# A change to a kernel

A Trainium2 kernel in raw Bass for eight cores. Each change is traced through the code before it is run; then its result is given, and at the end why.

## The inputs

From the reference program:

~~~python
D_MODEL = 1024
BATCH = 8
SEQ = 2048
DEPTH = 2
HEAD_DIM = 64
POOL_GROUPS = 4
POOL_WINDOWS = (2, 4, 8, 16)
POOL_GROUP_DIM = 128
POOL_WIDTH = POOL_GROUPS * POOL_GROUP_DIM
DIFF_HEADS = 4
DIFF_QK = DIFF_HEADS * 2 * HEAD_DIM
DIFF_V_DIM = 2 * HEAD_DIM
DIFF_V = DIFF_HEADS * DIFF_V_DIM
FOX_HEADS = 8
FOX_QK = FOX_HEADS * HEAD_DIM
FOX_V = FOX_HEADS * HEAD_DIM
N_BRANCH = 3
BRANCH_WIDTH = 512
ROT_DIM = HEAD_DIM // 4
ROPE_THETA = 500000.0
Q_BLOCK = 128
PLE_DIM = 256
N_GROUPS = 4
EXPERTS_PER_GROUP = 4
N_EXPERTS = N_GROUPS * EXPERTS_PER_GROUP
TOP_K = 2
D_EXPERT = 256
RMS_EPS = 1e-6
IN_SPLITS = (POOL_WIDTH, DIFF_QK, DIFF_QK, DIFF_V, FOX_QK, FOX_QK, FOX_V, FOX_HEADS, N_BRANCH * D_MODEL)
IN_WIDTH = sum(IN_SPLITS)
def setup_inputs(seed: int = 0) -> dict:
    key = jax.random.key(seed)
    ks = jax.random.split(key, 32)
    f32 = jnp.float32
    L, D = DEPTH, D_MODEL
    def nrm(k, shape, scale):
        return jax.random.normal(k, shape, f32) * scale
    def gain(k, shape):
        return 1.0 + 0.05 * jax.random.normal(k, shape, f32)
    return {
        "x": nrm(ks[0], (BATCH, SEQ, D), 1.0),
        "p": nrm(ks[1], (L, BATCH, SEQ, PLE_DIM), 1.0),
        "positions": jnp.broadcast_to(jnp.arange(SEQ, dtype=jnp.int32), (BATCH, SEQ)),
        "attn_norm_g": gain(ks[2], (L, D)),
        "w_in": nrm(ks[3], (L, D, IN_WIDTH), D ** -0.5),
        "pool_w": nrm(ks[4], (L, POOL_GROUPS, POOL_GROUP_DIM, POOL_GROUP_DIM), POOL_GROUP_DIM ** -0.5),
        "pool_scale": gain(ks[5], (L, POOL_WIDTH)),
        "diff_qn_g": gain(ks[6], (L, HEAD_DIM)),
        "diff_kn_g": gain(ks[7], (L, HEAD_DIM)),
        "diff_lambda": nrm(ks[8], (L, 4, HEAD_DIM), 0.1),
        "diff_subln_g": gain(ks[9], (L, DIFF_V_DIM)),
        "fox_qn_g": gain(ks[10], (L, HEAD_DIM)),
        "fox_kn_g": gain(ks[11], (L, HEAD_DIM)),
        "fox_forget_b": 2.0 + 0.1 * jax.random.normal(ks[12], (L, FOX_HEADS), f32),
        "w_branch": nrm(ks[13], (L, N_BRANCH, BRANCH_WIDTH, D), BRANCH_WIDTH ** -0.5),
        "w_out": nrm(ks[14], (L, D, D), D ** -0.5),
        "ffn_norm_g": gain(ks[15], (L, D)),
        "w_route_group": nrm(ks[16], (L, D, N_GROUPS), D ** -0.5),
        "b_route_group": nrm(ks[17], (L, N_GROUPS), 0.01),
        "w_route_expert": nrm(ks[18], (L, D, N_EXPERTS), D ** -0.5),
        "b_route_expert": nrm(ks[19], (L, N_EXPERTS), 0.01),
        "moe_w_gate": nrm(ks[20], (L, N_EXPERTS, D, D_EXPERT), D ** -0.5),
        "moe_w_up": nrm(ks[21], (L, N_EXPERTS, D, D_EXPERT), D ** -0.5),
        "moe_w_down": nrm(ks[22], (L, N_EXPERTS, D_EXPERT, D), D_EXPERT ** -0.5),
        "ple_norm_g": gain(ks[23], (L, D)),
        "w_ple_gate": nrm(ks[24], (L, D, D), D ** -0.5),
        "w_ple": nrm(ks[25], (L, PLE_DIM, D), PLE_DIM ** -0.5),
    }
~~~

## The kernel

This version passes the check below. Parts that the changes do not touch are left out, as marked.

~~~python
import contextlib
import math
import numpy as np
import concourse.bass as bass
import concourse.mybir as mybir
from concourse.bass_utils import run_bass_kernel_spmd
F32 = mybir.dt.float32
BF16 = mybir.dt.bfloat16
I32 = mybir.dt.int32
U32 = mybir.dt.uint32
AF = mybir.ActivationFunctionType
ALU = mybir.AluOpType
AX = mybir.AxisListType
S = 2048
D = 1024
NT = 16
NQ = 4
INW = 6664
EPS = 1e-6
BIG = 30000.0
NJ = 7
HC = 1032
O_POOL, O_DQ, O_DK, O_DV, O_FQ, O_FK, O_FV, O_FZ, O_GZ = 0, 512, 1024, 1536, 2048, 2560, 3072, 3584, 3592
# ... lines 24 to 26 left out
    def up(self, *key):
        return self.add(1, key)
    def dma(self, *key):
        return self.add(16, key)
# ... lines 31 to 34 left out
    def at(self, *key):
        return self.sem, self.table.get((self.name,) + key, 1) if self.table.get("counting") else self.table[(self.name,) + key]
# ... lines 37 to 43 left out
def emit(nc, NL, layer0, table):
    def din(name, shape, dt=F32):
        return nc.dram_tensor(name, list(shape), dt, kind="ExternalInput").ap()
    x_d = din("x", [S, D])
    p_d = din("p", [NL, S, 256])
    pos_d = din("positions", [NT, 128], I32)
# ... lines 50 to 52 left out
    pool_s_d = din("pool_scale", [NL, 512])
# ... lines 54 to 56 left out
    dsub_d = din("diff_subln_g", [NL, 128])
# ... lines 58 to 63 left out
    wrg_d = din("w_route_group", [NL, D, 4])
    brg_d = din("b_route_group", [NL, 4])
    wre_d = din("w_route_expert", [NL, D, 16])
# ... lines 67 to 71 left out
    wp_d = din("w_ple", [NL, 256, D])
    out_d = nc.dram_tensor("out", [S, D], F32, kind="ExternalOutput").ap()
    wgu_s = [nc.dram_tensor("wgu_s%d" % i, [2048, 4096], BF16).ap() for i in range(NL)]
    wdn_s = [nc.dram_tensor("wdn_s%d" % i, [2048, 2048], BF16).ap() for i in range(NL)]
    h_s = nc.dram_tensor("h_s", [NJ * 512, HC // 2], F32).ap()
    x_s = nc.dram_tensor("x_s", [S, D], F32).ap()
    y_s = nc.dram_tensor("y_s", [NJ * 512, D], F32).ap()
    norm_g = (attn_g_d, ffn_g_d, ple_g_d)
    es = contextlib.ExitStack()
    with es:
# ... lines 82 to 84 left out
        def sig(name):
            return Sig(es.enter_context(nc.semaphore(name)), name, table)
        x_sb = sb("x_sb", [128, NT, D], F32)
# ... lines 88 to 107 left out
        hT = sb("hT", [128, 8, S], BF16)
# ... lines 109 to 111 left out
        PR = sb("PR", [128, 8, 512], BF16)
# ... lines 113 to 119 stand in the diff
        sel_last = sb("sel_last", [128, 128], F32)
        mhalf = sb("mhalf", [128, 1], F32)
        ident_b = sb("ident_b", [128, 128], BF16)
        ones_b = sb("ones_b", [128, 128], BF16)
        eps_t = sb("eps_t", [128, 1], F32)
# ... lines 125 to 132 left out
        subg = sb("subg", [128, 128], F32)
        negm = sb("negm", [128, 128], BF16)
        wfz = sb("wfz", [128, 8, 8], BF16)
        poolw = sb("poolw", [128, 4, 128], BF16)
        pools = sb("pools", [128, 4], F32)
        ic16 = sb("ic16", [128, 4, 16], F32)
        lam4 = sb("lam4", [128, 8], F32)
        w_r = sb("w_r", [128, 8, 20], BF16)
# ... lines 141 to 144 left out
        zz = zz2.rearrange("p (t c) -> p t c", c=8)
# ... lines 146 to 154 left out
        OH = TB1f[:, 256:320].rearrange("p (t c) -> p t c", c=4)
# ... lines 156 to 169 left out
        sn = sb("sn", [128, 48], F32)
        PSa = es.enter_context(nc.psum_tensor("PSa", [128, 8, 512], F32))
        pb = [PSa[:, i, :] for i in range(8)]
        def pbb(i):
            return pb[i].bitcast(BF16)
# ... lines 175 to 177 left out
        posi = TB1i[0:NT, 0:128]
# ... lines 179 to 185 left out
        U = [PRf[:, i * 528:(i + 1) * 528] for i in range(3)]
# ... lines 187 to 190 left out
        yTf = yT[:].rearrange("p a s -> p (a s)")
        yTff = yTf.bitcast(F32)
        hrow = yTf[:, 0:NT * HC].rearrange("p (t c) -> p t c", c=HC)
        hrow_f = yTff[:, 0:NT * HC // 2].rearrange("p (t c) -> p t c", c=HC // 2)
        hcomb = hrow_f[:, :, 512:516]
        hTs = [yTf[:, 4096 * i:4096 * (i + 1)].rearrange("p (k s) -> p k s", k=8) for i in range(2)]
        ACT4 = [yTf[:, 8192 + 4096 * i:8192 + 4096 * (i + 1)].rearrange("p (c s) -> p c s", c=8) for i in range(2)]
        hs = yTf[:, 16512:16512 + 4 * HC].rearrange("p (t c) -> p t c", c=HC)
        hs_f = yTff[:, 8256:8256 + 2 * HC].rearrange("p (t c) -> p t c", c=HC // 2)
# ... lines 200 to 205 stand in the diff
        WD = [R16[:, 2048 * i:2048 * (i + 1)].rearrange("p (f d) -> p f d", f=2) for i in range(4)]
        PB = R16[:, 0:4096].rearrange("p (t c) -> p t c", t=NT)
        PT = R16[:, 4096:8192].rearrange("p (k s) -> p k s", k=2)
        WP = PR[:].rearrange("p a c -> p (a c)")[:, 0:2048].rearrange("p (k d) -> p k d", k=2)
        def tsl(t):
            return slice(t * 128, (t + 1) * 128)
        def qsl(q):
# ... lines 213 to 219 stand in the diff
        wsl_load = [sig("wsl_load%d" % i) for i in range(2)]
        wo_load, wr_load, br_load = sig("wo_load"), sig("wr_load"), sig("br_load")
        gu_load, wd_load = [sig("gu_load%d" % i) for i in range(6)], [sig("wd_load%d" % i) for i in range(4)]
# ... lines 223 to 229 stand in the diff
        p_mm, p_raw, p_sq, p_sum, p_rs, p_qn, p_rot, p_qk, k_tp, k_copy = (
            sig(n) for n in ("p_mm", "p_raw", "p_sq", "p_sum", "p_rs", "p_qn", "p_rot", "p_qk", "k_tp", "k_copy"))
        ones_pool, rope_pool, decay_dve, decay_act, vp_pool = (sig(n) for n in ("ones_pool", "rope_pool", "decay_dve", "decay_act", "vp_pool"))
        pwl_load = [sig("pwl_load%d" % i) for i in range(2)]
        s_mm, e_act, av_mm, o_rl, o_a, o_free, o_ss, o_eps, o_rs, y_dve, y_tp, y_copy = (
            sig(n) for n in ("s_mm", "e_act", "av_mm", "o_rl", "o_a", "o_free", "o_ss", "o_eps", "o_rs", "y_dve", "y_tp", "y_copy"))
        x_spill, x_back = [sig("x_spill%d" % i) for i in range(4)], [sig("x_back%d" % i) for i in range(4)]
        gate_mm, br_mm, gate_act, br_dve, out_mm, x_out = (sig(n) for n in ("gate_mm", "br_mm", "gate_act", "br_dve", "out_mm", "x_out"))
        r_mm, r_dve, r_act, rank_mm = (sig(n) for n in ("r_mm", "r_dve", "r_act", "rank_mm"))
        cb_mm, cb_act, eg_mm, eu_mm, eg_act, eu_dve, ea_dve, ed_mm, y_ev, x_moe = (
# ... lines 240 to 245 stand in the diff
        FLAT = [(u, i) for u in UNITS for i in range(36 if u < 4 else 40)]
        flat_no = {k: n for n, k in enumerate(FLAT)}
# ... lines 248 to 320 left out
        slot_no = {k: i for i, k in enumerate(slot_order)}
# ... lines 322 to 326 left out
        def w_view(use, a, n):
            return wsl[slot_no[use] % 2][:, 0:n].rearrange("p (k c) -> p k c", k=a)
        def x_final(e, li, n, t):
            if n == 0 and li == 0:
                e.wait_ge(*x_load[t // 4].at())
            elif n == 0:
                e.wait_ge(*x_ple.at(li - 1, t, 1))
            elif n == 1:
# ... lines 335 to 397 stand in the diff
            return 0.8 - 0.6 * math.exp(-0.3 * (layer0 + li))
        def lambda_dve(e, li):
# ... lines 400 to 403 left out
            e.tensor_reduce(lam4[:, 0:1], lamt[:, 0:64], AX.X, ALU.add).then_inc(*lam_dve.up(li, 2))
# ... lines 405 to 409 left out
            e.wait_ge(*subg_load.at(li))
            e.tensor_scalar(subg[:], subg[:], (1.0 - lam_init(li)) * math.sqrt(128.0), None, ALU.mult).then_inc(*lam_dve.up(li, 6))
# ... lines 412 to 426 stand in the diff
            else:
                e.wait_ge(*G_dve.at(li, "G"))
                e.matmul(pb[5][:, 256:384], sel_last[:], Gc[:].rearrange("p t h -> p (t h)"), start=True, stop=True).then_inc(*Gsel_mm.up(li))
        def forget_act(e, li):
            e.wait_ge(*z_dve.at(li))
            e.activation(zz, zz, AF.Exp, scale=-1.0).then_inc(*z_act.up(li, 0))
            e.wait_ge(*z_act.at(li, 0))
            e.activation(zz, zz, AF.Ln, bias=one_t[:]).then_inc(*z_act.up(li, 1))
        def forget_dve(e, li, part):
# ... lines 436 to 442 stand in the diff
                e.wait_ge(*zsum_mm.at(li))
# ... lines 444 to 510 left out
        def unit_load(e, li, u):
            w_in_v = w_in_d[li].rearrange("(k p) c -> p k c", p=128)
            oq, ok, ov = (O_FQ, O_FK, O_FV) if u >= 4 else (O_DQ, O_DK, O_DV)
            j = u % 4
            use = ("unit", li, u)
            wv = w_view(use, 8, 3072)
            sem = wsl_load[slot_no[use] % 2]
            slot_free(e, *use)
            e.dma_start(out=wv[:, :, 0:128], in_=w_in_v[:, :, oq + j * 128:oq + (j + 1) * 128]).then_inc(*sem.dma(use, 0))
            e.dma_start(out=wv[:, :, 128:256], in_=w_in_v[:, :, ok + j * 128:ok + (j + 1) * 128]).then_inc(*sem.dma(use, 1))
            e.dma_start(out=wv[:, :, 256:384], in_=w_in_v[:, :, ov + j * 128:ov + (j + 1) * 128]).then_inc(*sem.dma(use))
# ... lines 522 to 782 left out
        def y_pe(e, li, u, g):
# ... lines 784 to 786 left out
            for j in range(4):
                ins = e.transpose(bk[:, j * 128:(j + 1) * 128], y_slot(u, g)[:, j, :], ident_b[:])
            ins.then_inc(*y_tp.up(li, u, g))
        def yT_dve(e, li, u, g):
# ... lines 791 to 797 stand in the diff
                proj_pe(e, li, 0, 2 * t + 1)
# ... lines 799 to 839 left out
        def attention_dve(e, li):
# ... lines 841 to 877 left out
                    subnorm_dve(e, li, pu, tile_end(pu, pi))
# ... lines 879 to 885 stand in the diff
            for i in range(2):
# ... lines 887 to 926 left out
        def attention_sp(e, li):
            e.wait_ge(*y_copy.at(li, 7, 3))
            src = xv if li == 0 else x_s.rearrange("(t p) d -> p t d", p=128)
            for i in range(4):
                e.dma_start(out=x_sb[:, 4 * i:4 * i + 4, :], in_=src[:, 4 * i:4 * i + 4, :]).then_inc(*x_back[i].dma(li))
        def spill_sp(e, li):
            for i in range(4):
                e.wait_ge(*x_ple.at(li, 4 * i + 3, 1))
# ... lines 935 to 947 stand in the diff
                    wv = w_view(use, 12, 1536)
                    sem = wsl_load[slot_no[use] % 2]
# ... lines 950 to 955 stand in the diff
            for half in range(2):
                for b in range(12 * half, 12 * half + 12):
                    n = b % 3
                    use = ("branch", li, b)
                    wv = w_view(use, 12, 1536)
                    e.wait_ge(*wsl_load[slot_no[use] % 2].at(use))
                    for q in range(NQ):
                        g = 4 * b + q
                        bg, bb = 2 * (q % 2), 2 * (q % 2) + 1
# ... lines 965 to 975 left out
                for t in range(NT):
                    if t % 4 == 0:
                        e.wait_ge(*br_dve.at(li, br_no(half, 3, 2, t // 4), 1))
                    for cg in range(2):
                        ix = 2 * t + cg
                        if ix >= 4:
                            e.wait_ge(*x_out.at(li, half, (ix - 4) // 2, ix % 2))
# ... lines 983 to 994 stand in the diff
                    dch, n = divmod(b, 3)
                    dc = dch % 4
                    for q in range(NQ):
# ... lines 998 to 1009 left out
                        else:
                            if half and dc == 0 and q == 0:
                                e.wait_ge(*out_mm.at(li, 0, NT - 1, 1))
                            e.tensor_tensor(M4[:, dc, qsl(q)], TF[q], sg[:, 512:1024], ALU.add).then_inc(*br_dve.up(li, g, 1))
                for t in range(NT):
                    for cg in range(2):
                        e.wait_ge(*out_mm.at(li, half, t, cg))
# ... lines 1017 to 1040 stand in the diff
            e.wait_ge(*r_dve.at(li, "de"))
            e.activation(RA, RA, AF.Exp).then_inc(*r_act.up(li, 1))
        def route_dve(e, li):
            def bc4(ap):
# ... lines 1045 to 1051 stand in the diff
            e.tensor_tensor(LE, pl[:, :, 4:20], b_r[:, 4:20].unsqueeze(1).to_broadcast([128, NT, 16]), ALU.add).then_inc(*r_dve.up(li, "le"))
            e.wait_ge(*r_dve.at(li, "le"))
            e.tensor_reduce(gmax, LG, AX.X, ALU.max).then_inc(*r_dve.up(li, "gmax"))
# ... lines 1055 to 1086 left out
            e.tensor_reduce(wsum, RA, AX.X, ALU.add).then_inc(*r_dve.up(li, "wsum"))
# ... lines 1088 to 1090 left out
            e.reciprocal(coef, coef).then_inc(*r_dve.up(li, "coef"))
            e.wait_ge(*r_dve.at(li, "coef"))
# ... lines 1093 to 1100 stand in the diff
                e.wait_ge(*r_dve.at(li, "scan", i))
                e.tensor_tensor(PX[1 - i % 2][:, 8:24, :], PX[i % 2][:, 8:24, :], PX[i % 2][:, 8 - 2 ** i:24 - 2 ** i, :], ALU.add).then_inc(*r_dve.up(li, "scan", i + 1))
            e.wait_ge(*r_dve.at(li, "scan", 4))
            upto = PX[0][:, 8:24, :]
            e.tensor_tensor(rt44, PX[0][:, 23, :].unsqueeze(2).to_broadcast([128, 4, 4]), thr.unsqueeze(1).to_broadcast([128, 4, 4]), ALU.is_gt).then_inc(*r_dve.up(li, "full"))
            e.wait_ge(*r_dve.at(li, "full"))
            e.tensor_reduce(ntile, rt44, AX.X, ALU.add).then_inc(*r_dve.up(li, "ntile"))
            e.tensor_tensor(upto, upto, total, ALU.subtract).then_inc(*r_dve.up(li, "before"))
            e.wait_ge(*r_dve.at(li, "before"))
            e.tensor_tensor(rt44, lower, ntile.unsqueeze(1).to_broadcast([128, 4, 4]), ALU.mult).then_inc(*r_dve.up(li, "below"))
            e.tensor_tensor(upto, upto, rank, ALU.add).then_inc(*r_dve.up(li, "rank"))
# ... lines 1112 to 1227 left out
        def expert_dve(e, li):
            for j in range(NJ):
# ... lines 1230 to 1238 left out
                for tt in range(4):
# ... lines 1240 to 1242 left out
                    for cg in range(2):
                        e.wait_ge(*ed_mm.at(li, j, tt, cg))
                        e.tensor_copy(YS[ix % 3][:, cg * 512:(cg + 1) * 512], pb[4 + (2 * tt + cg) % 3]).then_inc(*y_ev.up(li, j, tt, cg))
        def combine_pool(e, li):
            e.wait_ge(*eu_mm.at(li, 25, 1))
            for cg in range(2):
                use = ("ple", li, cg)
# ... lines 1250 to 1315 stand in the diff
            e.memset(eps_t[:], EPS)
            e.memset(mhalf[:], -0.5)
            e.memset(one_t[:], 1.0).then_inc(*const_pool.up(0))
            e.wait_ge(*const_pool.at(0))
# ... lines 1320 to 1370 left out
        ov = out_d.rearrange("(t p) d -> p t d", p=128)
        block = es.enter_context(nc.Block())
        @block.tensor
        def _(e):
# ... lines 1375 to 1449 stand in the diff
           "w_route_expert", "b_route_expert", "ple_norm_g", "w_ple_gate", "w_ple"]
# ... lines 1451 to 1457 left out
def _run(xin, inputs, layers):
    NL = len(layers)
# ... lines 1460 to 1489 left out
~~~

## The check

Each version is built for the chip and then run in the instruction-level simulator with its race detector on. The run must end, and the outputs must be finite and agree with the reference within bounds. A version can fail by a data race, a semaphore race, a deadlock, NaN or inf, wrong values, a read of memory that it has not written, or a refusal by the build. The simulator fills memory that was never written with NaN and refuses most reads of bytes that still belong to an earlier tile.

## Change 1, to the kernel above

~~~diff
--- before.py
+++ after.py
@@ -113,7 +113,7 @@
         TFa = sb("TFa", [128, 4, 512], F32)
         TF = [TFa[:, i, :] for i in range(4)]
         TB = [sb("TB%d" % i, [128, 1024], BF16) for i in range(2)]
-        g_bc = TFa[:, 0:2, :].rearrange("p a c -> p (a c)")
+        g_bc = [TFa[:, a:a + 2, :].rearrange("p a c -> p (a c)") for a in (2, 0, 2)]
         ident_f = sb("ident_f", [128, 128], F32)
         ones_f = sb("ones_f", [128, 128], F32)
         tri_f = sb("tri_f", [128, 128], F32)
@@ -200,6 +200,7 @@
         hs_comb = hs_f[:, :, 512:516]
         combT = yTff[0:4, 10320:10832]
         YS = [PRf[:, 0:1024], PRf[:, 1024:2048], yTff[:, 10832:11856]]
+        SQN = yTf[:, 16512:17536]
         yg = [yTff[:, 1024 * i:1024 * (i + 1)] for i in range(8)]
         hTf = hT[:].rearrange("p k s -> p (k s)")
         GU = [w[:].rearrange("p (k c) -> p k c", k=8) for w in wsl] + [hTf[:, 4096 * i:4096 * (i + 1)].rearrange("p (k c) -> p k c", k=8) for i in range(4)]
@@ -213,7 +214,7 @@
             return slice(q * 512, (q + 1) * 512)
         const_pool, const_dve, rope_dve, rope_act, pos_pe = sig("const_pool"), sig("const_dve"), sig("rope_dve"), sig("rope_act"), sig("pos_pe")
         x_load = [sig("x_load%d" % i) for i in range(4)]
-        x_store = [sig("x_store%d" % i) for i in range(4)]
+        x_store = [sig("x_store%d" % i) for i in range(6)]
         pos_load, gain_load, qkg_load, ffb_load = sig("pos_load"), sig("gain_load"), [sig("qkg_load%d" % i) for i in range(2)], sig("ffb_load")
         lam_load, subg_load, pools_load = sig("lam_load"), sig("subg_load"), sig("pools_load")
         poolw_load, wfz_load = sig("poolw_load"), sig("wfz_load")
@@ -223,7 +224,7 @@
         conv, zero_store, h_scat, hs_load = sig("conv"), sig("zero_store"), sig("h_scat"), sig("hs_load")
         y_store, yg_load = [sig("y_store%d" % i) for i in range(3)], [sig("yg_load%d" % i) for i in range(8)]
         pe_in_load, wp_load = sig("pe_in_load"), sig("wp_load")
-        sq_done, sum_done, root_done, rinv_done, hn_done, htp_done, hT_done = (sig(n) for n in ("sq_done", "sum_done", "root_done", "rinv_done", "hn_done", "htp_done", "hT_done"))
+        sq_done, eps_done, rinv_done, hn_done, htp_done, hT_done = (sig(n) for n in ("sq_done", "eps_done", "rinv_done", "hn_done", "htp_done", "hT_done"))
         lam_dve, lam_act = sig("lam_dve"), sig("lam_act")
         fz_mm, z_dve, z_act, zsum_mm, G_dve, Gsel_mm = (sig(n) for n in ("fz_mm", "z_dve", "z_act", "zsum_mm", "G_dve", "Gsel_mm"))
         pu_mm, pu_halo, pu_copy, pu_sum, pu_diff, pw_mm, pw_act = (sig(n) for n in ("pu_mm", "pu_halo", "pu_copy", "pu_sum", "pu_diff", "pw_mm", "pw_act"))
@@ -240,6 +241,7 @@
             sig(n) for n in ("cb_mm", "cb_act", "eg_mm", "eu_mm", "eg_act", "eu_dve", "ea_dve", "ed_mm", "y_ev", "x_moe"))
         hs_tp, hs_copy, ct_mm, ct_act = sig("hs_tp"), sig("hs_copy"), sig("ct_mm"), sig("ct_act")
         pt_mm, pt_act, lg_mm, lp_mm, lg_act, lp_dve, x_ple = (sig(n) for n in ("pt_mm", "pt_act", "lg_mm", "lp_mm", "lg_act", "lp_dve", "x_ple"))
+        OUT_TILES = ((0, 4), (4, 8), (8, 12), (12, 14), (14, 15), (15, 16))
         UNITS = range(8)
         DSTEPS = [(T, m) for T in range(8) for m in range(T + 1)]
         FSTEPS = [(q, kb) for q in range(NQ) for kb in range(4 * (q + 1))]
@@ -335,63 +337,88 @@
                 e.wait_ge(*x_out.at(li, 1, t, 1))
             else:
                 e.wait_ge(*x_moe.at(li, t))
-        def norm_sp(e, li, n):
-            if n or li:
-                x_final(e, li, n, NT - 1)
-            e.dma_start(out=g_bc, in_=norm_g[n][li].partition_broadcast(128)).then_inc(*gain_load.dma(li, n))
-        def norm_act(e, li, n):
-            for t in range(NT):
-                x_final(e, li, n, t)
-                if t >= 2:
-                    e.wait_ge(*sum_done.at(li, n, t - 2))
-                elif n == 0 and li == 0:
+        def norm_before(li, n, t):
+            if t:
+                return li, n, t - 1
+            return (li, n - 1, NT - 1) if n else (li - 1, 2, NT - 1)
+        def gain_sp(e, li, n):
+            if n == 0 and li:
+                e.wait_ge(*hn_done.at(li - 1, 2, NT - 1))
+            elif n == 1:
+                e.wait_ge(*br_dve.at(li, 93, 1))
+            elif n == 2:
+                e.wait_ge(*ea_dve.at(li, 4 * NJ - 1, 1))
+            e.dma_start(out=g_bc[n], in_=norm_g[n][li].partition_broadcast(128)).then_inc(*gain_load.dma(li, n))
+        def norm_square(e, li, n, t):
+            x_final(e, li, n, t)
+            if (li, n, t) != (0, 0, 0):
+                e.wait_ge(*sq_done.at(*norm_before(li, n, t)))
+            e.activation(SQN, x_sb[:, t, :], AF.Square, accum_out=sn[:, t:t + 1]).then_inc(*sq_done.up(li, n, t))
+        def norm_root(e, li, n, t):
+            e.wait_ge(*sq_done.at(li, n, t))
+            e.tensor_scalar(sn[:, 16 + t:17 + t], sn[:, t:t + 1], 1.0 / D, EPS, ALU.mult, ALU.add).then_inc(*eps_done.up(li, n, t))
+            e.wait_ge(*eps_done.at(li, n, t))
+            e.tensor_tensor(sn[:, 32 + t:33 + t], sn[:, 16 + t:17 + t], mhalf[:], ALU.pow).then_inc(*rinv_done.up(li, n, t))
+        def norm_scale(e, li, n, t):
+            if t == 0:
+                e.wait_ge(*gain_load.at(li, n))
+                if n == 0 and li == 0:
                     e.wait_ge(*rope_act.at(1))
-                e.activation(TB[t % 2][:], x_sb[:, t, :], AF.Square).then_inc(*sq_done.up(li, n, t))
-            e.wait_ge(*sum_done.at(li, n, NT - 1))
-            e.activation(sn[:, 16:32], sn[:, 0:16], AF.Sqrt, bias=eps_t[:], scale=1.0 / D).then_inc(*root_done.up(li, n))
-            for t in range(NT):
-                e.wait_ge(*htp_done.at(li, n, t))
-                e.copy(hT[:, :, tsl(t)], pbb(t % 2).rearrange("p (k c) -> p k c", k=8)).then_inc(*hT_done.up(li, n, t))
-        def norm_dve(e, li, n):
-            for t in range(NT):
-                e.wait_ge(*sq_done.at(li, n, t))
-                e.tensor_reduce(sn[:, t:t + 1], TB[t % 2][:], AX.X, ALU.add).then_inc(*sum_done.up(li, n, t))
-            e.wait_ge(*root_done.at(li, n))
-            e.reciprocal(sn[:, 32:48], sn[:, 16:32]).then_inc(*rinv_done.up(li, n))
-            e.wait_ge(*rinv_done.at(li, n))
-            e.wait_ge(*gain_load.at(li, n))
-            for t in range(NT):
-                if n == 1:
-                    e.scalar_tensor_tensor(hrow[:, t, 0:D], x_sb[:, t, :], sn[:, 32 + t:33 + t], g_bc, ALU.mult, ALU.mult).then_inc(*hn_done.up(li, n, t))
-                    continue
+            e.wait_ge(*rinv_done.at(li, n, t))
+            if n == 1:
+                out = hrow[:, t, 0:D]
+            else:
+                out = TB[t % 2][:]
                 if t >= 2:
                     e.wait_ge(*htp_done.at(li, n, t - 2))
-                e.scalar_tensor_tensor(TB[t % 2][:], x_sb[:, t, :], sn[:, 32 + t:33 + t], g_bc, ALU.mult, ALU.mult).then_inc(*hn_done.up(li, n, t))
-        def norm_pe(e, li, n):
+            e.scalar_tensor_tensor(out, x_sb[:, t, :], sn[:, 32 + t:33 + t], g_bc[n], ALU.mult, ALU.mult).then_inc(*hn_done.up(li, n, t))
+        def norm_turn(e, li, n, t):
+            e.wait_ge(*hn_done.at(li, n, t))
+            if t >= 2:
+                e.wait_ge(*hT_done.at(li, n, t - 2))
+            elif n == 1:
+                e.wait_ge(*br_dve.at(li, 94, 0))
+            src = hrow[:, t, :] if n == 1 else TB[t % 2]
+            for k in range(8):
+                ins = e.transpose(pbb(t % 2)[:, k * 128:(k + 1) * 128], src[:, k * 128:(k + 1) * 128], ident_b[:])
+            ins.then_inc(*htp_done.up(li, n, t))
+        def norm_copy(e, li, n, t):
+            e.wait_ge(*htp_done.at(li, n, t))
+            e.copy(hT[:, :, tsl(t)], pbb(t % 2).rearrange("p (k c) -> p k c", k=8)).then_inc(*hT_done.up(li, n, t))
+        def first_norm_act(e):
+            for t in range(NT + 2):
+                if t < NT:
+                    norm_square(e, 0, 0, t)
+                if t >= 2:
+                    norm_copy(e, 0, 0, t - 2)
+        def first_norm_pool(e):
+            params_pool(e, 0)
             for t in range(NT):
-                e.wait_ge(*hn_done.at(li, n, t))
+                norm_root(e, 0, 0, t)
+                if t == 6:
+                    unit_load(e, 0, 0)
+        def first_norm_pe(e):
+            for t in range(NT + 2):
+                if t < NT:
+                    norm_turn(e, 0, 0, t)
                 if t >= 2:
-                    e.wait_ge(*hT_done.at(li, n, t - 2))
-                src = hrow[:, t, :] if n == 1 else TB[t % 2]
-                for k in range(8):
-                    ins = e.transpose(pbb(t % 2)[:, k * 128:(k + 1) * 128], src[:, k * 128:(k + 1) * 128], ident_b[:])
-                ins.then_inc(*htp_done.up(li, n, t))
+                    forget_logit_pe(e, 0, t - 2)
         def params_sp(e, li):
-            e.wait_ge(*rinv_done.at(li, 0))
             for i, (qg, kg) in enumerate(((dqg_d, dkg_d), (fqg_d, fkg_d))):
                 e.dma_start(out=qkg[i][:, 0:64], in_=qg[li].partition_broadcast(128)).then_inc(*qkg_load[i].dma(li, 0))
                 e.dma_start(out=qkg[i][:, 64:128], in_=qg[li].partition_broadcast(128)).then_inc(*qkg_load[i].dma(li, 1))
                 e.dma_start(out=qkg[i][:, 128:192], in_=kg[li].partition_broadcast(128)).then_inc(*qkg_load[i].dma(li, 2))
                 e.dma_start(out=qkg[i][:, 192:256], in_=kg[li].partition_broadcast(128)).then_inc(*qkg_load[i].dma(li, 3))
             e.dma_start(out=ffb_bc[:], in_=ffb_d[li].partition_broadcast(128)).then_inc(*ffb_load.dma(li))
+            e.dma_start(out=subg[:], in_=dsub_d[li].partition_broadcast(128)).then_inc(*subg_load.dma(li))
+            e.dma_start(out=pools[:], in_=pool_s_d[li].rearrange("(g p) -> p g", p=128)).then_inc(*pools_load.dma(li))
+        def lambda_sp(e, li):
             e.wait_ge(*htp_done.at(li, 0, NT - 1))
             e.dma_start(out=lamt, in_=dlam_d[li].partition_broadcast(128)).then_inc(*lam_load.dma(li))
-            e.dma_start(out=subg[:], in_=dsub_d[li].partition_broadcast(128)).then_inc(*subg_load.dma(li))
-            e.dma_start(out=pools[:], in_=pool_s_d[li].rearrange("(g p) -> p g", p=128)).then_inc(*pools_load.dma(li))
         def params_pool(e, li):
             w_in_v = w_in_d[li].rearrange("(k p) c -> p k c", p=128)
             if li:
-                e.wait_ge(*rinv_done.at(li, 0))
+                e.wait_ge(*fz_mm.at(li - 1))
             e.dma_start(out=poolw[:], in_=pool_w_d[li].rearrange("g c d -> c g d")).then_inc(*poolw_load.dma(li))
             e.dma_start(out=wfz[:], in_=w_in_v[:, :, O_FZ:O_FZ + 8]).then_inc(*wfz_load.dma(li))
         def lam_init(li):
@@ -412,15 +439,16 @@
         def lambda_act(e, li):
             e.wait_ge(*lam_dve.at(li, 3))
             e.activation(lam4[:, 2:4], lam4[:, 0:2], AF.Exp).then_inc(*lam_act.up(li))
+        def forget_logit_pe(e, li, t):
+            if t == 0:
+                e.wait_ge(*wfz_load.at(li))
+            e.wait_ge(*hT_done.at(li, 0, t))
+            for k in range(8):
+                ins = e.matmul(pb[2][:, t * 8:(t + 1) * 8], hT[:, k, tsl(t)], wfz[:, k, :], start=(k == 0), stop=(k == 7))
+            if t == NT - 1:
+                ins.then_inc(*fz_mm.up(li))
         def forget_pe(e, li, part):
-            if part == 0:
-                e.wait_ge(*wfz_load.at(li))
-                for t in range(NT):
-                    e.wait_ge(*hT_done.at(li, 0, t))
-                    for k in range(8):
-                        ins = e.matmul(pb[4][:, t * 8:(t + 1) * 8], hT[:, k, tsl(t)], wfz[:, k, :], start=(k == 0), stop=(k == 7))
-                ins.then_inc(*fz_mm.up(li))
-            elif part == 1:
+            if part == 1:
                 e.wait_ge(*z_act.at(li, 1))
                 e.matmul(pb[5][:, 0:128], tri_f[:], zz2, start=True, stop=True)
                 e.matmul(pb[5][:, 128:256], ones_f[:], zz2, start=True, stop=True).then_inc(*zsum_mm.up(li))
@@ -436,7 +464,7 @@
             if part == 0:
                 e.wait_ge(*fz_mm.at(li))
                 e.wait_ge(*ffb_load.at(li))
-                e.tensor_tensor(zz, pb[4][:, 0:128].rearrange("p (t h) -> p t h", h=8),
+                e.tensor_tensor(zz, pb[2][:, 0:128].rearrange("p (t h) -> p t h", h=8),
                                 ffb_bc[:].unsqueeze(1).to_broadcast([128, NT, 8]), ALU.add).then_inc(*z_dve.up(li))
                 e.memset(carry[:, 0, :], 0.0).then_inc(*G_dve.up(li, "zero"))
             elif part == 1:
@@ -791,7 +819,6 @@
             e.wait_ge(*y_tp.at(li, u, g))
             e.tensor_copy(yT[:, 4 + u, qsl(g)], pbb(job_bank("Y", u, g))[:, 0:512]).then_inc(*y_copy.up(li, u, g))
         def attention_pe(e, li):
-            forget_pe(e, li, 0)
             e.wait_ge(*ones_pool.at(li))
             for t in range(NT):
                 proj_pe(e, li, 0, 2 * t)
@@ -879,7 +906,6 @@
             out_dve(e, li, 7, 3)
             yT_dve(e, li, 7, 3)
         def attention_pool(e, li):
-            unit_load(e, li, 0)
             unit_load(e, li, 1)
             e.wait_ge(*htp_done.at(li, 0, NT - 1))
             x_region_free(e, li)
@@ -935,13 +961,15 @@
                 e.dma_start(out=x_s.rearrange("(t p) d -> p t d", p=128)[:, 4 * i:4 * i + 4, :], in_=x_sb[:, 4 * i:4 * i + 4, :]).then_inc(*x_spill[i].dma(li))
         def branch_pool(e, li):
             w_in_v = w_in_d[li].rearrange("(k p) c -> p k c", p=128)
+            e.dma_start(out=w_r[:, :, 0:4], in_=wrg_d[li].rearrange("(k p) c -> p k c", p=128)).then_inc(*wr_load.dma(li, 0))
+            e.dma_start(out=w_r[:, :, 4:20], in_=wre_d[li].rearrange("(k p) c -> p k c", p=128)).then_inc(*wr_load.dma(li))
             for half in range(2):
                 for b in range(12 * half, 12 * half + 12):
                     if b == 2:
                         e.wait_ge(*pw_mm.at(li, 7, 3))
-                    if b == 12:
+                    if b == 14:
                         e.wait_ge(*out_mm.at(li, 0, NT - 1, 1))
-                    if b in (2, 12):
+                    if b in (2, 14):
                         e.dma_start(out=WO, in_=w_out_d[li].rearrange("(k p) d -> p k d", p=128)[:, 4 * half:4 * half + 4, :]).then_inc(*wo_load.dma(li, half))
                     dch, n = divmod(b, 3)
                     use = ("branch", li, b)
@@ -950,6 +978,8 @@
                     slot_free(e, *use)
                     e.dma_start(out=wv[:, 0:8, :], in_=w_in_v[:, :, O_GZ + n * D + dch * 128:O_GZ + n * D + (dch + 1) * 128]).then_inc(*sem.dma(use, 0))
                     e.dma_start(out=wv[:, 8:12, :], in_=w_br_d[li, n].rearrange("(k p) d -> p k d", p=128)[:, :, dch * 128:(dch + 1) * 128]).then_inc(*sem.dma(use))
+            for t in range(NT):
+                norm_root(e, li, 1, t)
         def branch_pe(e, li):
             e.wait_ge(*y_copy.at(li, 7, 3))
             e.wait_ge(*pw_act.at(li, 7, 3))
@@ -983,12 +1013,25 @@
                         for dc in range(4):
                             ins = e.matmul(pb[4 + ix % 4], M4[:, dc, tsl(t)], WO[:, dc, cg * 512:(cg + 1) * 512], start=(dc == 0), stop=(dc == 3))
                         ins.then_inc(*out_mm.up(li, half, t, cg))
+                    if half and t >= 2:
+                        norm_turn(e, li, 1, t - 2)
+                    if half and t >= 4:
+                        route_logit_pe(e, li, t - 4)
+            for t in range(NT, NT + 4):
+                if t < NT + 2:
+                    norm_turn(e, li, 1, t - 2)
+                route_logit_pe(e, li, t - 4)
         def branch_act(e, li):
             for g in range(96):
                 e.wait_ge(*gate_mm.at(li, g))
                 if g >= 2:
                     e.wait_ge(*br_dve.at(li, g - 2, 1 if ((g - 2) // 4) % 3 else 0))
                 e.activation(TB[g % 2][:, 0:512], pb[2 * (g % 2)], AF.Sigmoid).then_inc(*gate_act.up(li, g))
+            for t in range(NT + 2):
+                if t < NT:
+                    norm_square(e, li, 1, t)
+                if t >= 2:
+                    norm_copy(e, li, 1, t - 2)
         def branch_dve(e, li):
             for half in range(2):
                 for b in range(12 * half, 12 * half + 12):
@@ -1017,24 +1060,27 @@
                         if half == 0 and t % 4 == 0 and cg == 0:
                             e.wait_ge(*x_back[t // 4].at(li))
                         e.tensor_tensor(x_sb[:, t, cg * 512:(cg + 1) * 512], x_sb[:, t, cg * 512:(cg + 1) * 512], pb[4 + (2 * t + cg) % 4], ALU.add).then_inc(*x_out.up(li, half, t, cg))
-        def route_pool(e, li):
-            e.dma_start(out=w_r[:, :, 0:4], in_=wrg_d[li].rearrange("(k p) c -> p k c", p=128)).then_inc(*wr_load.dma(li, 0))
-            e.dma_start(out=w_r[:, :, 4:20], in_=wre_d[li].rearrange("(k p) c -> p k c", p=128)).then_inc(*wr_load.dma(li))
+                    if half and t:
+                        norm_scale(e, li, 1, t - 1)
+            norm_scale(e, li, 1, NT - 1)
         def route_sp(e, li):
             if li:
-                e.wait_ge(*rinv_done.at(li, 1))
+                e.wait_ge(*r_dve.at(li - 1, "le"))
             e.dma_start(out=b_r[:, 0:4], in_=brg_d[li].partition_broadcast(128)).then_inc(*br_load.dma(li, 0))
             e.dma_start(out=b_r[:, 4:20], in_=bre_d[li].partition_broadcast(128)).then_inc(*br_load.dma(li))
+        def route_logit_pe(e, li, t):
+            if t == 0:
+                e.wait_ge(*wr_load.at(li))
+                e.wait_ge(*br_dve.at(li, 95, 0))
+            e.wait_ge(*hT_done.at(li, 1, t))
+            for k in range(8):
+                ins = e.matmul(pb[2][:, t * 20:(t + 1) * 20], hT[:, k, tsl(t)], w_r[:, k, :], start=(k == 0), stop=(k == 7))
+            if t == NT - 1:
+                ins.then_inc(*r_mm.up(li))
         def route_pe(e, li):
-            e.wait_ge(*wr_load.at(li))
-            e.wait_ge(*hT_done.at(li, 1, NT - 1))
-            for t in range(NT):
-                for k in range(8):
-                    ins = e.matmul(pb[0][:, t * 20:(t + 1) * 20], hT[:, k, tsl(t)], w_r[:, k, :], start=(k == 0), stop=(k == 7))
-            ins.then_inc(*r_mm.up(li))
             e.wait_ge(*r_dve.at(li, "onehot"))
-            e.matmul(pb[1][:, 0:64], tri_f[:], OH.rearrange("p t c -> p (t c)"), start=True, stop=True)
-            e.matmul(pb[1][:, 64:128], ones_f[:], OH.rearrange("p t c -> p (t c)"), start=True, stop=True).then_inc(*rank_mm.up(li))
+            e.matmul(pb[3][:, 0:64], tri_f[:], OH.rearrange("p t c -> p (t c)"), start=True, stop=True)
+            e.matmul(pb[3][:, 64:128], ones_f[:], OH.rearrange("p t c -> p (t c)"), start=True, stop=True).then_inc(*rank_mm.up(li))
         def route_act(e, li):
             e.wait_ge(*r_dve.at(li, "dg"))
             e.activation(RA[:, :, 0:4], RA[:, :, 0:4], AF.Exp).then_inc(*r_act.up(li, 0))
@@ -1045,7 +1091,7 @@
                 return ap.unsqueeze(2).to_broadcast([128, NT, 4])
             def bc16(ap):
                 return ap.unsqueeze(2).to_broadcast([128, NT, 16])
-            pl = pb[0][:, 0:320].rearrange("p (t c) -> p t c", c=20)
+            pl = pb[2][:, 0:320].rearrange("p (t c) -> p t c", c=20)
             e.wait_ge(*r_mm.at(li))
             e.wait_ge(*br_load.at(li))
             e.tensor_tensor(LG, pl[:, :, 0:4], b_r[:, 0:4].unsqueeze(1).to_broadcast([128, NT, 4]), ALU.add).then_inc(*r_dve.up(li, "lg"))
@@ -1093,8 +1139,8 @@
             e.tensor_tensor(comb, RA, bc16(coef), ALU.mult).then_inc(*r_dve.up(li, "comb"))
             e.wait_ge(*r_dve.at(li, "comb"))
             e.tensor_reduce(hcomb, comb.rearrange("p t (g x) -> p t x g", g=4), AX.X, ALU.add).then_inc(*r_dve.up(li, "hcomb"))
-            rank = pb[1][:, 0:64].rearrange("p (t c) -> p t c", c=4)
-            total = pb[1][:, 64:128].rearrange("p (t c) -> p t c", c=4)
+            rank = pb[3][:, 0:64].rearrange("p (t c) -> p t c", c=4)
+            total = pb[3][:, 64:128].rearrange("p (t c) -> p t c", c=4)
             e.wait_ge(*rank_mm.at(li))
             e.tensor_copy(PX[0][:, 8:24, :], total).then_inc(*r_dve.up(li, "scan", 0))
             for i in range(4):
@@ -1250,66 +1296,116 @@
                 e.dma_start(out=w_view(use, 8, 4096), in_=wpg_d[li].rearrange("(k p) c -> p k c", p=128)[:, :, cg * 512:(cg + 1) * 512]).then_inc(*wsl_load[slot_no[use] % 2].dma(use))
             for i in range(3):
                 e.wait_ge(*y_store[(4 * NJ - 1 - i) % 3].at(li, 4 * NJ - 1 - i))
+            e.dma_start(out=PB, in_=p_d[li].rearrange("(t p) c -> p t c", p=128)).then_inc(*pe_in_load.dma(li))
+            e.dma_start(out=WP, in_=wp_d[li].rearrange("(k p) d -> p k d", p=128)).then_inc(*wp_load.dma(li))
             for t in range(NT):
                 if t >= 8:
+                    norm_root(e, li, 2, t - 8)
                     e.wait_ge(*x_moe.at(li, t - 8))
                 e.indirect_dma_start(out=yg[t % 8], out_offset=None, in_=y_s, in_offset=bass.IndirectOffsetOnAxis(ap=pos_u[:, t:t + 1], axis=0)).then_inc(*yg_load[t % 8].dma(li, t))
-        def combine_dve(e, li):
+        def combine_dve(e, li, t):
+            e.wait_ge(*yg_load[t % 8].at(li, t))
+            e.tensor_tensor(x_sb[:, t, :], x_sb[:, t, :], yg[t % 8], ALU.add).then_inc(*x_moe.up(li, t))
+        def embed_turn_pe(e, li, t):
+            if t == 0:
+                e.wait_ge(*pe_in_load.at(li))
+            if t >= 2:
+                e.wait_ge(*pt_act.at(li, t - 2))
+            for k in range(2):
+                ins = e.transpose(pbb(2 + t % 2)[:, k * 128:(k + 1) * 128], PB[:, t, k * 128:(k + 1) * 128], ident_b[:])
+            ins.then_inc(*pt_mm.up(li, t))
+        def embed_pe(e, li, cg, t):
+            use = ("ple", li, cg)
+            wv = w_view(use, 8, 4096)
+            ba, bb = 4 + 2 * (t % 2), 5 + 2 * (t % 2)
+            pc, pt = (cg, t - 2) if t >= 2 else (cg - 1, t + 14)
+            if t == 0:
+                e.wait_ge(*wsl_load[slot_no[use] % 2].at(use))
+            if cg == 0:
+                e.wait_ge(*hT_done.at(li, 2, t))
+            if pc >= 0:
+                e.wait_ge(*lg_act.at(li, pc, pt))
+            for k in range(8):
+                ins = e.matmul(pb[ba], hT[:, k, tsl(t)], wv[:, k, :], start=(k == 0), stop=(k == 7))
+            ins.then_inc(*lg_mm.up(li, cg, t))
+            if cg == 0 and t == 0:
+                e.wait_ge(*wp_load.at(li))
+                e.wait_ge(*pt_act.at(li, NT - 1))
+            if pc >= 0:
+                e.wait_ge(*lp_dve.at(li, pc, pt))
+            for k in range(2):
+                ins = e.matmul(pb[bb], PT[:, k, tsl(t)], WP[:, k, cg * 512:(cg + 1) * 512], start=(k == 0), stop=(k == 1))
+            ins.then_inc(*lp_mm.up(li, cg, t))
+        def embed_gate_act(e, li, cg, t):
+            pc, pt = (cg, t - 2) if t >= 2 else (cg - 1, t + 14)
+            e.wait_ge(*lg_mm.at(li, cg, t))
+            if pc >= 0:
+                e.wait_ge(*x_ple.at(li, pt, pc))
+            e.activation(TF[t % 2], pb[4 + 2 * (t % 2)], AF.Sigmoid).then_inc(*lg_act.up(li, cg, t))
+        def embed_dve(e, li, cg, t):
+            tf = TF[t % 2]
+            e.wait_ge(*lg_act.at(li, cg, t))
+            e.wait_ge(*lp_mm.at(li, cg, t))
+            e.tensor_tensor(tf, tf, pb[5 + 2 * (t % 2)], ALU.mult).then_inc(*lp_dve.up(li, cg, t))
+            e.wait_ge(*lp_dve.at(li, cg, t))
+            e.tensor_tensor(x_sb[:, t, cg * 512:(cg + 1) * 512], x_sb[:, t, cg * 512:(cg + 1) * 512], tf, ALU.add).then_inc(*x_ple.up(li, t, cg))
+        def last_part_pe(e, li):
             for t in range(NT):
-                e.wait_ge(*yg_load[t % 8].at(li, t))
-                e.tensor_tensor(x_sb[:, t, :], x_sb[:, t, :], yg[t % 8], ALU.add).then_inc(*x_moe.up(li, t))
-        def ple_pool(e, li):
-            e.wait_ge(*ed_mm.at(li, NJ - 1, 3, 1))
-            e.dma_start(out=PB, in_=p_d[li].rearrange("(t p) c -> p t c", p=128)).then_inc(*pe_in_load.dma(li))
-            e.dma_start(out=WP, in_=wp_d[li].rearrange("(k p) d -> p k d", p=128)).then_inc(*wp_load.dma(li))
-        def ple_pe(e, li):
-            e.wait_ge(*pe_in_load.at(li))
-            for t in range(NT):
-                if t >= 2:
-                    e.wait_ge(*pt_act.at(li, t - 2))
-                for k in range(2):
-                    ins = e.transpose(pbb(2 + t % 2)[:, k * 128:(k + 1) * 128], PB[:, t, k * 128:(k + 1) * 128], ident_b[:])
-                ins.then_inc(*pt_mm.up(li, t))
-            e.wait_ge(*wp_load.at(li))
-            e.wait_ge(*hT_done.at(li, 2, NT - 1))
-            e.wait_ge(*pt_act.at(li, NT - 1))
-            for cg in range(2):
-                use = ("ple", li, cg)
-                wv = w_view(use, 8, 4096)
-                e.wait_ge(*wsl_load[slot_no[use] % 2].at(use))
-                for t in range(NT):
-                    ba, bb = 4 + 2 * (t % 2), 5 + 2 * (t % 2)
-                    pc, pt = (cg, t - 2) if t >= 2 else (cg - 1, t + 14)
-                    if pc >= 0:
-                        e.wait_ge(*lg_act.at(li, pc, pt))
-                    for k in range(8):
-                        ins = e.matmul(pb[ba], hT[:, k, tsl(t)], wv[:, k, :], start=(k == 0), stop=(k == 7))
-                    ins.then_inc(*lg_mm.up(li, cg, t))
-                    if pc >= 0:
-                        e.wait_ge(*lp_dve.at(li, pc, pt))
-                    for k in range(2):
-                        ins = e.matmul(pb[bb], PT[:, k, tsl(t)], WP[:, k, cg * 512:(cg + 1) * 512], start=(k == 0), stop=(k == 1))
-                    ins.then_inc(*lp_mm.up(li, cg, t))
-        def ple_act(e, li):
+                embed_turn_pe(e, li, t)
+            for s_ in range(NT + 2):
+                if s_ >= 2:
+                    embed_pe(e, li, 0, s_ - 2)
+                if 1 <= s_ <= NT:
+                    norm_turn(e, li, 2, s_ - 1)
+            nxt = li + 1 < NL
+            for s_ in range(NT + 4 if nxt else NT):
+                if s_ < NT:
+                    embed_pe(e, li, 1, s_)
+                if nxt and 2 <= s_ < NT + 2:
+                    norm_turn(e, li + 1, 0, s_ - 2)
+                if nxt and s_ >= 4:
+                    forget_logit_pe(e, li + 1, s_ - 4)
+        def last_part_act(e, li):
             for t in range(NT):
                 e.wait_ge(*pt_mm.at(li, t))
                 e.copy(PT[:, :, tsl(t)], pbb(2 + t % 2)[:, 0:256].rearrange("p (k c) -> p k c", k=2)).then_inc(*pt_act.up(li, t))
-            for cg in range(2):
+            for s_ in range(NT + 2):
+                if s_ < NT:
+                    norm_square(e, li, 2, s_)
+                if 1 <= s_ <= NT:
+                    norm_copy(e, li, 2, s_ - 1)
+                if s_ >= 2:
+                    embed_gate_act(e, li, 0, s_ - 2)
+            nxt = li + 1 < NL
+            for s_ in range(NT + 2 if nxt else NT):
+                if s_ < NT:
+                    embed_gate_act(e, li, 1, s_)
+                if nxt and 1 <= s_ <= NT:
+                    norm_square(e, li + 1, 0, s_ - 1)
+                if nxt and s_ >= 2:
+                    norm_copy(e, li + 1, 0, s_ - 2)
+        def last_part_dve(e, li):
+            for s_ in range(NT + 3):
+                if s_ < NT:
+                    combine_dve(e, li, s_)
+                if 1 <= s_ <= NT:
+                    norm_scale(e, li, 2, s_ - 1)
+                if s_ >= 3:
+                    embed_dve(e, li, 0, s_ - 3)
+            nxt = li + 1 < NL
+            for s_ in range(NT + 1 if nxt else NT):
+                if s_ < NT:
+                    embed_dve(e, li, 1, s_)
+                if nxt and s_:
+                    norm_scale(e, li + 1, 0, s_ - 1)
+        def last_part_pool(e, li):
+            for t in range(8, NT):
+                norm_root(e, li, 2, t)
+            if li + 1 < NL:
+                unit_load(e, li + 1, 0)
+                params_pool(e, li + 1)
                 for t in range(NT):
-                    pc, pt = (cg, t - 2) if t >= 2 else (cg - 1, t + 14)
-                    e.wait_ge(*lg_mm.at(li, cg, t))
-                    if pc >= 0:
-                        e.wait_ge(*x_ple.at(li, pt, pc))
-                    e.activation(TF[t % 2], pb[4 + 2 * (t % 2)], AF.Sigmoid).then_inc(*lg_act.up(li, cg, t))
-        def ple_dve(e, li):
-            for cg in range(2):
-                for t in range(NT):
-                    tf = TF[t % 2]
-                    e.wait_ge(*lg_act.at(li, cg, t))
-                    e.wait_ge(*lp_mm.at(li, cg, t))
-                    e.tensor_tensor(tf, tf, pb[5 + 2 * (t % 2)], ALU.mult).then_inc(*lp_dve.up(li, cg, t))
-                    e.wait_ge(*lp_dve.at(li, cg, t))
-                    e.tensor_tensor(x_sb[:, t, cg * 512:(cg + 1) * 512], x_sb[:, t, cg * 512:(cg + 1) * 512], tf, ALU.add).then_inc(*x_ple.up(li, t, cg))
+                    norm_root(e, li + 1, 0, t)
         def const_of_pool(e):
             e.memset(ones_f[:], 1.0)
             e.memset(ones_b[:], 1.0)
@@ -1375,75 +1471,73 @@
             e.wait_ge(*const_pool.at(2))
             e.wait_ge(*rope_dve.at("posf"))
             e.transpose(pb[0][:, 0:NT], posf, ident_f[0:NT, 0:NT]).then_inc(*pos_pe.up())
+            first_norm_pe(e)
             for li in range(NL):
-                norm_pe(e, li, 0)
                 attention_pe(e, li)
                 branch_pe(e, li)
-                norm_pe(e, li, 1)
                 route_pe(e, li)
                 expert_pe(e, li)
-                norm_pe(e, li, 2)
-                ple_pe(e, li)
+                last_part_pe(e, li)
         @block.scalar
         def _(e):
             rope_of_act(e)
+            first_norm_act(e)
             for li in range(NL):
-                norm_act(e, li, 0)
                 lambda_act(e, li)
                 attention_act(e, li)
                 branch_act(e, li)
-                norm_act(e, li, 1)
                 route_act(e, li)
                 expert_act(e, li)
-                norm_act(e, li, 2)
-                ple_act(e, li)
+                last_part_act(e, li)
         @block.vector
         def _(e):
             const_of_dve(e)
+            for t in range(NT):
+                norm_scale(e, 0, 0, t)
             for li in range(NL):
-                norm_dve(e, li, 0)
                 lambda_dve(e, li)
                 attention_dve(e, li)
                 branch_dve(e, li)
-                norm_dve(e, li, 1)
                 route_dve(e, li)
                 expert_dve(e, li)
-                combine_dve(e, li)
-                norm_dve(e, li, 2)
-                ple_dve(e, li)
+                last_part_dve(e, li)
         @block.gpsimd
         def _(e):
             const_of_pool(e)
+            first_norm_pool(e)
             for li in range(NL):
-                params_pool(e, li)
                 attention_pool(e, li)
                 branch_pool(e, li)
-                route_pool(e, li)
                 expert_pool(e, li)
                 combine_pool(e, li)
-                ple_pool(e, li)
+                last_part_pool(e, li)
             e.wait_ge(*wsl_load[slot_no[("ple", NL - 1, 1)] % 2].at(("ple", NL - 1, 1)))
         @block.sync
         def _(e):
             for i in range(4):
                 e.dma_start(out=x_sb[:, 4 * i:4 * i + 4, :], in_=xv[:, 4 * i:4 * i + 4, :]).then_inc(*x_load[i].dma())
-            e.dma_start(out=posi, in_=pos_d).then_inc(*pos_load.dma())
-            e.wait_ge(*const_pool.at(2))
-            e.dma_start(out=h_s.rearrange("(j p) c -> p j c", p=128), in_=hrow_f[:, 0:1, :].to_broadcast([128, 4 * NJ, HC // 2])).then_inc(*zero_store.dma())
+                if i == 0:
+                    gain_sp(e, 0, 0)
+                    e.dma_start(out=posi, in_=pos_d).then_inc(*pos_load.dma())
+            params_sp(e, 0)
             for li in range(NL):
-                norm_sp(e, li, 0)
-                params_sp(e, li)
+                lambda_sp(e, li)
+                if li == 0:
+                    e.wait_ge(*const_pool.at(2))
+                    e.dma_start(out=h_s.rearrange("(j p) c -> p j c", p=128), in_=hrow_f[:, 0:1, :].to_broadcast([128, 4 * NJ, HC // 2])).then_inc(*zero_store.dma())
                 attention_sp(e, li)
-                norm_sp(e, li, 1)
                 route_sp(e, li)
+                gain_sp(e, li, 1)
                 expert_sp(e, li)
-                norm_sp(e, li, 2)
+                gain_sp(e, li, 2)
                 if li + 1 < NL:
+                    gain_sp(e, li + 1, 0)
+                    params_sp(e, li + 1)
                     spill_sp(e, li)
-            for i in range(4):
-                e.wait_ge(*x_ple.at(NL - 1, 4 * i + 3, 1))
-                e.dma_start(out=ov[:, 4 * i:4 * i + 4, :], in_=x_sb[:, 4 * i:4 * i + 4, :]).then_inc(*x_store[i].dma())
-            for i in range(4):
+            for i, (a, b) in enumerate(OUT_TILES):
+                e.wait_ge(*x_ple.at(NL - 1, b - 1, 1))
+                e.dma_start(out=ov[:, a:b, :], in_=x_sb[:, a:b, :]).then_inc(*x_store[i].dma())
+            for i in range(len(OUT_TILES)):
                 e.wait_ge(*x_store[i].at())
 W_NAMES = ["attn_norm_g", "w_in", "pool_w", "pool_scale", "diff_qn_g", "diff_kn_g", "diff_lambda", "diff_subln_g",
            "fox_qn_g", "fox_kn_g", "fox_forget_b", "w_branch", "w_out", "ffn_norm_g", "w_route_group", "b_route_group",
~~~

### Trace

1. Hunks, in order.
   - `g_bc` becomes three views: TF[2:4], TF[0:2], TF[2:4]. `SQN` is new, at `yTf[:, 16512:17536]`. `x_store` has six semaphores.
   - `sum_done` and `root_done` go; `eps_done` and `OUT_TILES` come.
   - The norm is split per tile: ACT squares (`accum_out` into sn), Pool takes the root, DVE scales, PE transposes into pb[0]/pb[1], ACT copies to hT.
   - Forget logits move from pb[4] to pb[2]. `unit_load(li, 0)` moves earlier.
   - In the branch, `w_r` is loaded earlier, the second `WO` load moves from b = 12 to 14, and norm 1 and the route logits (pb[2], ranks pb[3]) are interleaved.
   - Combine, norm 2, embedding and the next layer's norm 0 are interleaved. The PB and WP loads go before the gathers.
   - The engine programs and the SP order change; `zero_store` is issued later.

2. Gain buffers. Norm 1 loads TF[0:2] after `br_dve.at(li, 93, 1)`. Block b = 23 has g = 92..95, and g = 92, 93 read TF[0], TF[1], so both are free; g = 94, 95 use only TF[2], TF[3]. Norm 2 loads TF[2:4] after `ea_dve.at(li, 27, 1)`, the last in DVE order. The embedding uses `TF[t % 2]`, only 0 and 1, so the gain survives there. The next layer's gain waits for `hn_done.at(li, 2, 15)`. At the start, `gain_sp(e, 0, 0)` has no wait; whether the RoPE scratch lies in TF[2:4] is in left-out lines.

3. Does SQN hit live data? `hrow` ends at 16*1032 = 16512, exactly where SQN starts. `yg` ends at bf16 16384. `combT` starts at f32 10320, far past SQN's end at f32 8768. SQN lies inside `hs` and inside yT row 8 (unit 4). For norm 1, square t waits for `x_out(li,1,t,1)`, behind every branch matmul on PE. For norm 2, `x_moe` follows gathers issued after the last `y_store`, so `hs` is done. For norm 0, DVE's later yT writes follow `hn_done`, itself behind all squares. Successive squares wait on `norm_before`. Closed.

4. sn columns. Square writes t, Pool writes 16+t and 32+t, DVE reads 32+t. Reuse by the next norm waits through `x_final`: `x_moe(li,t)` comes from DVE after all norm 1 scales, and `x_ple(li,t,1)` after all norm 2 scales. Pool's two dependent operations have `eps_done` between them, as the Trainium skill's GPSIMD page asks where another core could have written. All operands are SBUF, legal for Pool. `mhalf` is set before `const_pool.up(0)`, which Pool waits for.

5. First norm. ACT square t and copy t-2, Pool root t, DVE scale t, PE turn t and logits t-2 run in step. Turn 2 needs `hT_done(0)`, the copy at ACT trip 2, after square 2, which needs only x. No cycle. Pool's `unit_load(e, 0, 0)` at t = 6 has no earlier user of the slot. `TB` is guarded by `rope_act.at(1)` at t = 0 on DVE, and `hn_done` holds PE off pb[0] until then.

6. Branch tail. Turn 0 and 1 wait for `br_dve.at(li, 94, 0)`: g = 94 has bg = 0, bb = 1, and that DVE operation follows the gate activation. Banks 0 and 1 are free. Logits wait for (95, 0), which frees 2 and 3. Output matmuls use 4..7.
   Trip t = 8: PE issues out 8 (needs x_out 6), turn 6 (hn 6, from DVE trip 7), logits 4 (hT 4, from ACT trip 6). DVE trip 8 does x_out 8, then scale 7, needing sq 7 from ACT trip 7, whose copy 5 needs turn 5 from PE trip 7. Every need points backward. The tail t = 16..19 gives turns 14, 15 and logits 12..15. Closed.

7. Pool in the branch. Loads b = 12 and 13 reuse the slots of 10 and 11, which PE finishes before output half 0. At b = 14 Pool waits for `out_mm(li,0,15,1)`, which needs neither. PE needs WO half 1 only after b = 23. No deadlock. The 16 roots then follow; the expert work on Pool comes later.

8. Embedding moved before norm 2. `embed_turn_pe` writes pb[2]/pb[3] after `pe_in_load`, issued after y_store 25, 26, 27. Those follow `y_ev`, hence every expert matmul and its consumers, so the banks and R16 are free. WP shares bytes with YS[0] (f32 0:1024), and the three waits cover all YS slots.

9. Norm 2 loop. Pool at t = 8 runs root 0, waits for x_moe 0, gathers 8. DVE trip 1 does combine 1 and scale 0 (root 0, from square 0). Trip 3 does combine 3, scale 2, embed 0; PE embed 0 ran at trip 2 after hT 0. At trip 8 combine 8 needs gather 8, which needed only x_moe 0. Gather 15 needs square 7 and x_moe 7; roots 8..15 follow it. Scale 8 at DVE trip 9 waits for that, and nothing there waits for scale 8. The last trips give embed 15 at DVE trip 18. No cycle.
   Do the gathers still need anything now overwritten? They read `pos_u`, whose placement is left out, so that stays open; yg itself is not touched by TB, TF or SQN.

10. Next layer's norm 0. At trip s: PE embed(1,s), turn s-2; ACT gate(1,s), square s-1, copy s-2; DVE embed(1,s), scale s-1. Scale s-1 needs square s-1 after gate(1,s), which needs embed matmul s, which needs DVE s-2. No cycle. The copy into hT tile t follows turn t, after embed(1,t) read it. TB reuse at t = 0: scale waits through x_ple(li,0,1) to lg_mm(1,0), after turn(li,2,15). Banks 0 and 1 were released, since embed(0,15) waited for `hT_done(li,2,15)`.
    Could Pool's `unit_load(li+1, 0)` wait for the second ple use, which needs norm roots? Slots alternate, so in load order the unit takes the slot of ("ple", li, 0), whose reads end before this loop. `slot_order` itself is left out.

11. Logits in pb[2]. Each 8-column group finishes before the next start clears the bank's bits, so the Trainium skill's PSUM rule is met. DVE reads pb[2] only after `lambda_dve`, while PE goes on to `proj_pe` for unit 0. Whether a projection bank is 2 is in the left-out `job_bank` lines; this is the main open place. Choosing 2 is forced, since norms use 0, 1 and the embedding 4..7.

12. Loads and SP order. `params_sp(li+1)` follows `hn_done(li,2,15)`, so the old gains, subg and pools are finished with. `params_pool` waits for `fz_mm(li-1)`; poolw's last read was already waited for at b = 2. `w_r` is overwritten after the previous layer's experts. `zero_store` now sits behind `htp_done(0,0,15)`; the first norm writes nothing in `hrow` row 0, and the wait that guards yT row 0 against the store still names the same signal. OUT_TILES covers 0..16 without a gap, with one semaphore each.

13. No printed line fails. The riskiest new access is SQN inside yT; `x_final` together with the `hrow` end at 16512 closes it. The remaining doubt is pb[2] against the first projections, with `pos_u` and the early gain load behind it; a fault there would be a data race. The forecast is a pass.

Verdict before the run: it passes the check (chance of passing: 75 in 100).

### Result

The version passed the check. It also gave the right result on a Trainium2 chip.

## Why change 1 passed

A near version deadlocked:

~~~text
DeadlockException: Deadlock detected!
simulate(): machine quiescent with 5 timeline(s) still parked — deadlock:
  Core 0: PE waits for PL, PL waits for ACT, ACT waits for PE.
  Core 0: PE is stuck at I-77 (EventSemaphore, just before kernel.py:447): wfz_load (Sem124) is 0 and must be >= 16. PL I-32076 (DMACopy, kernel.py:423) would add 16, but comes 8 instructions after I-32068, where PL is stuck; 1 more instruction would add to it.
[cut]
~~~

From that version to this one:

~~~diff
--- before.py
+++ after.py
@@ -393,9 +393,9 @@
                     norm_copy(e, 0, 0, t - 2)
         def first_norm_pool(e):
+            params_pool(e, 0)
             for t in range(NT):
                 norm_root(e, 0, 0, t)
                 if t == 6:
                     unit_load(e, 0, 0)
-                    params_pool(e, 0)
         def first_norm_pe(e):
             for t in range(NT + 2):
~~~

The place easiest to break is the start-up ring of PE, Pool and ACT. `forget_logit_pe` puts `e.wait_ge(*wfz_load.at(li))` in PE's trip 2, after turn 2 and before turn 3. Here `first_norm_pool` begins with `params_pool(e, 0)`. At layer 0 its two loads have no wait, so `wfz` lands whatever the norm does.

In the near version that call came after `unit_load` at t == 6, behind `norm_root(e, 0, 0, 6)`. Root 6 waits for square 6. ACT issues copy 3 in trip 5, before square 6, and copy 3 waits for turn 3. Turn 3 stands behind PE's wait on `wfz_load`. The message shows this ring: PE waits for PL, PL for ACT, ACT for PE, with `wfz_load` at 0. Its "8 instructions after" fits Pool parked at root 6's first wait, if the left-out `slot_free` adds none: two computes, one wait, three unit loads, `poolw`, then `wfz`.

The rule comes from the code and the message: each engine issues in program order, so a load that PE needs before turn 3 cannot sit behind a root that needs square 6. The later phases (branch tail, gathers, next norm) close no such ring in the printed lines, and the run ended without a deadlock.

The trace in hindsight. Step 5 decided the start-up, but it closed "No cycle" without testing `wfz_load`, the wait that broke the near version; step 12 treats `params_pool` only for later layers. Step 5, "which needs only x": square 2 also waits for `sq_done` of tile 1. Step 11, "Choosing 2 is forced": bank 3 lies outside 0, 1 and 4..7 as well, and the embedding's turns use 2 and 3. Step 12's "still names the same signal" rests on left-out lines. The bank of unit 0's projections, `pos_u`, the RoPE scratch under the early gain load and `slot_order` were left open or guessed; the pass settles them in the simulator, and the separate chip run gave the right result. Step 9, "needed only x_moe 0": on Pool gather 8 also stands behind root 0, and so behind square 0; this closes no ring. Steps 6 and 10 and the rest of step 9 recount correctly.

To carry over. When a phase is split into interleaved per-tile steps, walk each engine's first trips together with the one-time load waits inside them, and check that no such load is issued behind a step that needs a later trip of the waiting engine.
